# A change to a kernel

A Trainium2 kernel in Tile for eight cores. Each change is traced through the code before it is run; then its result is given, and at the end why.

## The inputs

From the reference program:

~~~python
D_MODEL = 1024
BATCH = 1
SEQ = 1024
DEPTH = 1
HEAD_DIM = 64
SWA_HEADS = 8
SWA_KV_HEADS = 2
SWA_WINDOW = 128
DSA_HEADS = 8
DSA_KV_RANK = 128
IDX_HEADS = 8
IDX_DIM = 64
IDX_TOPK_MAX = 256
DSA_QBLOCK = 128
REL_BUCKETS = 32
REL_MAX_DIST = 128
N_SELF_HEADS = SWA_HEADS + DSA_HEADS
MEM_LEN = 256
MEM_HEADS = 4
MEM_HEAD_DIM = D_MODEL // MEM_HEADS
D_FF = 4 * D_MODEL
DN_ALPHA = (2.0 * DEPTH) ** 0.25
DN_BETA = (8.0 * DEPTH) ** -0.25
LN_EPS = 1e-5
NEG_INF = -1e30
IN_SPLITS = (SWA_HEADS * HEAD_DIM,
             SWA_KV_HEADS * HEAD_DIM,
             SWA_KV_HEADS * HEAD_DIM,
             DSA_HEADS * HEAD_DIM,
             DSA_KV_RANK,
             IDX_HEADS * IDX_DIM,
             IDX_DIM,
             IDX_HEADS)
D_IN = sum(IN_SPLITS)
MIX_WIDTH = (SWA_HEADS + DSA_HEADS) * HEAD_DIM
kernel_name = "hybrid_swa_sink_dsa_deepnorm_block"
~~~

The reference program's inputs, by name, type and shape, before any split over the cores:

~~~text
x: bfloat16 [1, 1024, 1024]
mem: bfloat16 [1, 256, 1024]
ln_emb_g: bfloat16 [1024]
ln_emb_b: bfloat16 [1024]
w_in: bfloat16 [1, 1024, 1992]
b_in: bfloat16 [1, 1992]
swa_sinks: bfloat16 [1, 8]
dsa_kv_norm_g: bfloat16 [1, 128]
dsa_w_uk: bfloat16 [1, 8, 128, 64]
dsa_w_uv: bfloat16 [1, 8, 128, 64]
idx_k_ln_g: bfloat16 [1, 64]
idx_k_ln_b: bfloat16 [1, 64]
rel_bias: bfloat16 [32, 16]
w_o: bfloat16 [1, 1024, 1024]
b_o: bfloat16 [1, 1024]
ln1_g: bfloat16 [1, 1024]
ln1_b: bfloat16 [1, 1024]
xa_wq: bfloat16 [1, 1024, 1024]
xa_bq: bfloat16 [1, 1024]
xa_wkv: bfloat16 [1, 1024, 2048]
xa_bkv: bfloat16 [1, 2048]
xa_wo: bfloat16 [1, 1024, 1024]
xa_bo: bfloat16 [1, 1024]
ln2_g: bfloat16 [1, 1024]
ln2_b: bfloat16 [1, 1024]
w_up: bfloat16 [1, 1024, 4096]
b_up: bfloat16 [1, 4096]
w_down: bfloat16 [1, 4096, 1024]
b_down: bfloat16 [1, 1024]
ln3_g: bfloat16 [1, 1024]
ln3_b: bfloat16 [1, 1024]
~~~

## The kernel

This version passes the check below. Parts that the changes do not touch are left out, as marked.

~~~python
import math
import numpy as np
import ml_dtypes
import concourse.bass as bass
from concourse import mybir
BF = mybir.dt.bfloat16
F32 = mybir.dt.float32
AF = mybir.ActivationFunctionType
ALU = mybir.AluOpType
AX = mybir.AxisListType
NBF = ml_dtypes.bfloat16
T, D, W, DFF = 1024, 1024, 128, 4096
EPS = 1e-5
NEG = -1e30
ALPHA = 2.0 ** 0.25
RG = [list(range(8))]
TOPK = 256
WIN = 0.5 / 512
C_QA, C_KA, C_VA, C_QB, C_CB, C_IQ, C_IK = 0, 512, 640, 768, 1280, 1408, 1920
def input_shard_spec():
    four = ("core_a", "core_b")
    return {
        "mem": (None, "hbm", None),
        "xa_wq": (None, None, four),
        "xa_bq": (None, four),
        "xa_wo": (None, four, None),
    }
def _bucket(dist):
    n = np.maximum(dist, 0)
    nf = np.maximum(n, 1).astype(np.float32)
    large = 16 + (np.log(nf / np.float32(16)) / np.float32(math.log(8.0)) * np.float32(16)).astype(np.int32)
    return np.where(n < 16, n, np.minimum(large, 31))
def _tables():
    eye = np.eye(128, dtype=np.float32)
# ... lines 35 to 37 left out
    E = np.zeros((128, 8, 8, 16), np.float32)
    for i in range(8):
        for j in range(16):
            E[16 * i + j, i, :, j] = 1
    J16 = (q[:, None] % 16 == np.arange(16)[None]).astype(np.float32)
    G = (q[:, None] // 16 == np.arange(8)[None]).astype(np.float32)
    ident = eye.astype(NBF)
    stat = np.concatenate([a_hi * eye, a_lo * eye, E.reshape(128, 1024), J16, G], axis=1).astype(NBF)
    per = np.zeros((8, 128, 1024 + 256 + 1024), np.float32)
    key = (128 * np.arange(8)[:, None, None] + np.arange(8)[None, :, None] + 8 * np.arange(16)[None, None, :]).reshape(-1)
    s = key[:256]
    for r in range(8):
        OH = np.zeros((4, 32, 4, 256), np.float32)
# ... lines 51 to 54 left out
        per[r, :, 0:1024] = OH.reshape(128, 1024)
        rel = (r + 8 * (q % 16))[:, None] + 128 - s[None]
        per[r, :, 1024:1280] = np.where((rel >= 0) & (rel < W), 0, NEG)
        t = 8 * q + r
        per[r, :, 1280:2304] = np.where(key[None] <= t[:, None], 0, NEG)
    bis = np.zeros((128, 18, 2), np.float32)
    for m, N in enumerate((8, 9)):
        for n in range(N):
            h = 0.25 * 0.5 ** n
            bis[:, 9 * m + n] = (-h / 2, h / 2) if n < N - 1 else (-h - WIN * (m == 0), -WIN * (m == 0))
    return ident, stat, per.astype(NBF).reshape(8 * 128, 2304), bis.reshape(128, 36)
def kernel(tc, ins, outs):
    nc = tc.nc
# ... lines 68 to 72 left out
    d_bis = nc.inline_tensor(t_bis, name="c_bis")
    mm = nc.tensor.matmul
    dma = nc.sync.dma_start
    def gate(after, inst):
        tc.add_manual_dep(inst.ins, after.ins.name, mybir.DependencyInfo(mybir.DependencyClass.Sync, mybir.DependencyReason.DATA), reason="gate")
    def after(anchor, inst):
        tc.add_manual_dep(inst.ins, anchor.ins.name, mybir.DependencyInfo(mybir.DependencyClass.NoSync, mybir.DependencyReason.DATA), reason="order")
    import contextlib
    with contextlib.ExitStack() as es:
        per_ = es.enter_context(tc.sbuf_pool(name="persist", bufs=1))
        sm = es.enter_context(tc.sbuf_pool(name="small", bufs=2))
        ps = es.enter_context(tc.psum_pool(name="ps", bufs=1))
        def bank(name, dt=F32):
            return ps.tile([128, 512 if dt == F32 else 1024], dt, name=name, tag="b", bufs=4)
        def wide(name):
            return ps.tile([128, 1024], F32, name=name, tag="w", bufs=2)
        ident = per_.tile([128, 128], BF, name="ident")
        stat = per_.tile([128, 1304], BF, name="stat")
        aI = [stat[:, 0:128], stat[:, 128:256]]
        E = stat[:, 256:1280]
        J16 = stat[:, 1280:1296]
        G8 = stat[:, 1296:1304]
        ones = per_.tile([128, 128], BF, name="ones")
        neghalf = per_.tile([128, 1], F32, name="neghalf")
        pcol = per_.tile([128, 96], F32, name="pcol")
        nc.vector.memset(ones[:], 1.0)
        nc.vector.memset(neghalf[:], -0.5)
        AB = per_.tile([128, 8, 2176], BF, name="AB")
        xT0 = per_.tile([128, 8, 128], BF, name="xT0", tag="xT", bufs=2)
        mixT = per_.tile([128, 8, 128], BF, name="mixT")
        big = es.enter_context(tc.sbuf_pool(name="big", bufs=1))
        place = {}
        class Zone:
            def __init__(self, start, size):
                self.at, self.end = start, start + size
            def tile(self, shape, dt, name, over=None):
                if over is not None:
                    place[name] = place[over[0]] + over[1]
                    return big.tile(shape, dt, name=name, offset=place[name])
                n = int(np.prod(shape[1:])) * (4 if dt == F32 else 2)
                n = (n + 31) // 32 * 32
                t = big.tile(shape, dt, name=name, offset=self.at)
                place[name] = self.at
                self.at += n
                assert self.at <= self.end, (name, self.at, self.end)
                return t
        ZA, ZB = 66048, 64 * 1024
        za, zb = Zone(0, ZA), Zone(ZA, ZB)
        zc_ = Zone(ZA + ZB, 16384)
        brow = zb.tile([1, 1992], BF, name="brow")
        wo_sb = zc_.tile([128, 8, 1024], BF, name="wo_sb")
        x_sb = za.tile([128, 1024], BF, name="x_sb")
        wi = za.tile([128, 8, 1992], BF, name="wi")
        wA = zb.tile([128, 8, 200], BF, name="wA")
        brA = zb.tile([1, 200], BF, name="brA")
        percore = zb.tile([128, 2304], BF, name="percore")
        OH, BM, CM = percore[:, 0:1024], percore[:, 1024:1280], percore[:, 1280:2304]
        bis = zb.tile([128, 36], F32, name="bis")
        prow = za.tile([96, 128], BF, name="prow")
        prow0 = za.tile([32, 128], BF, name="prow0")
        igb = za.tile([128, 2, 64], BF, name="igb")
        b3row = per_.tile([128, 1024], BF, name="b3row")
        qa_ = nc.scalar.dma_start
        qp = nc.gpsimd.dma_start
        def rows(q, tile, dst, src):
            n = src.shape[0] // 128
            q(out=tile[dst:dst + n, :], in_=src.rearrange("(k p) -> k p", p=128))
        dma(out=x_sb[:], in_=ins["x"][0].rearrange("(p r) d -> p r d", r=8)[:, bass.ds(pid, 1), :].rearrange("p o d -> p (o d)"))
        wv = ins["w_in"][0].rearrange("(k p) n -> p k n", p=128)
        def load_wi(c0, c1):
            dma(out=wi[:, :, c0:c1], in_=wv[:, :, c0:c1])
        IQ = zb.tile([128, 8, 128], BF, name="IQ")
        QA = zb.tile([128, 8, 128], BF, name="QA")
        Sel = zb.tile([128, 8 * 144], BF, name="Sel")
        relL = zb.tile([128, 2, 528], BF, name="relL")
        negt = zb.tile([128, 128], BF, name="negt")
        ABm = zb.tile([128, 2176], BF, name="ABm")
        wuv = zb.tile([128, 8, 128], BF, name="wuv")
# ... lines 151 to 157 left out
        qp(out=brA[:, 128:200], in_=ins["b_in"][:, C_IK:1992])
        qp(out=igb[:, 0, :], in_=ins["idx_k_ln_g"][:, :].to_broadcast([128, 64]))
        qp(out=igb[:, 1, :], in_=ins["idx_k_ln_b"][:, :].to_broadcast([128, 64]))
        qp(out=brow[:], in_=ins["b_in"][:, :])
        dma(out=wA[:, :, 0:128], in_=wv[:, :, C_CB:C_CB + 128])
        dma(out=wA[:, :, 128:200], in_=wv[:, :, C_IK:1992])
        load_wi(C_KA, C_KA + 256)
        load_wi(C_IQ, C_IQ + 512)
        dma(out=stat[:], in_=d_stat[:])
        dma(out=percore[:], in_=d_per[:, :].rearrange("(r p) n -> r p n", p=128)[bass.ds(pid, 1)].rearrange("o p n -> (o p) n"))
        qp(out=bis[:], in_=d_bis[:])
        load_wi(C_QB, C_QB + 512)
        wukin = za.tile([128, 8, 64], BF, name="wukin")
        rel4 = za.tile([128, 16], BF, name="rel4")
        sink_b = za.tile([128, 2], BF, name="sink_b")
        hd = nc.sync.snap(pid // 2)
        wkv = za.tile([128, 8, 2, 256], BF, name="wkv")
        wkvv = ins["xa_wkv"][0].rearrange("(k p) (t h d) -> t p k h d", p=128, t=2, h=4)
        bkv = za.tile([1, 2, 256], BF, name="bkv")
        mem_sb = za.tile([128, 1024], BF, name="mem_sb")
        wq_sb = za.tile([128, 8, 256], BF, name="wq_sb")
        xwo = za.tile([128, 2, 1024], BF, name="xwo")
        def mem_loads(after):
            first = []
            for t in range(2):
                first.append(dma(out=wkv[:, :, t, :], in_=wkvv[t][:, :, bass.ds(hd, 1), :].rearrange("p k o d -> p k (o d)")))
                dma(out=bkv[:, t, :], in_=ins["xa_bkv"][0].rearrange("(t h d) -> t h d", t=2, h=4)[t, bass.ds(hd, 1), :])
            gate(after, first[0])
            dma(out=mem_sb[:], in_=ins["mem"][0])
            dma(out=wq_sb[:], in_=ins["xa_wq"][0].rearrange("(k p) n -> p k n", p=128))
            dma(out=xwo[:], in_=ins["xa_wo"][0].rearrange("(k p) n -> p k n", p=128))
        def late_loads(after):
            gate(after, dma(out=wukin[:], in_=ins["dsa_w_uk"][0].rearrange("a c d -> c a d")))
            load_wi(C_QA, C_QA + 512)
            for jl in range(4):
                dma(out=rel4[32 * jl:32 * jl + 32, :], in_=ins["rel_bias"][:, :])
            dma(out=sink_b[:, 0:1], in_=ins["swa_sinks"][0].unsqueeze(1).unsqueeze(1).to_broadcast([8, 16, 1]))
            dma(out=sink_b[:, 1:2], in_=ins["rel_bias"][31, 8:16].unsqueeze(1).unsqueeze(1).to_broadcast([8, 16, 1]))
            rows(dma, prow, 64, ins["xa_bq"][0])
            for g in range(2):
                for t in range(2):
                    dma(out=wo_sb[64 * g:64 * g + 64, 4 * t:4 * t + 4, :],
                        in_=ins["w_o"][0, 512 * t + 256 * g:512 * t + 256 * g + 256, :].rearrange("(a d) n -> d a n", d=64))
            for g in range(2):
                dma(out=wuv[:, 4 * g:4 * g + 4, 64 * g:64 * g + 64], in_=ins["dsa_w_uv"][0, 4 * g:4 * g + 4].rearrange("a c d -> c a d"))
            rows(dma, prow, 0, ins["ln1_g"][0])
            rows(dma, prow, 8, ins["ln1_b"][0])
            rows(dma, prow, 16, ins["ln2_g"][0])
            rows(dma, prow, 24, ins["ln2_b"][0])
            rows(dma, prow, 32, ins["b_up"][0])
            for n, k in enumerate(("b_o", "xa_bo", "b_down")):
                dma(out=b3row[32 * n:32 * n + 1, :], in_=ins[k][:, :])
        def warm(n, anchor, src):
            wb = bank("wb")
            for _ in range(n):
                i_ = mm(wb[:], lhsT=ident[:], rhs=src, start=True, stop=True)
                if anchor is not None:
                    after(anchor, i_)
            return i_
        def stats_of(srcs, eps=EPS):
            st = sm.tile([128, len(srcs), 6], F32, name="st")
            for n, s_ in enumerate(srcs):
                nc.vector.bn_stats(st[:, n, :], s_)
            mv = sm.tile([128, 2], F32, name="mv")
            nc.vector.bn_aggr(mv[:], st[:])
            ve = sm.tile([128, 1], F32, name="ve")
            nc.vector.tensor_scalar(ve[:], mv[:, 1:2], eps, None, ALU.add)
            rs = sm.tile([128, 1], F32, name="rs")
            nc.gpsimd.tensor_tensor(rs[:], ve[:], neghalf[:], ALU.pow)
            return mv, rs
        def normalize_T(src, gcol, bcol, xT):
            mv, rs = stats_of([src[:, 0:512], src[:, 512:1024]])
            nm = sm.tile([128, 1], F32, name="nm")
            nc.vector.tensor_scalar(nm[:], mv[:, 0:1], rs[:], -1.0, ALU.mult, ALU.mult)
            z = sm.tile([128, 1024], BF, name="z", tag="pp", bufs=3)
            nc.vector.tensor_scalar(z[:, 0:512], src[:, 0:512], mv[:, 0:1], rs[:], ALU.subtract, ALU.mult)
            nc.scalar.activation(z[:, 512:1024], src[:, 512:1024], AF.Identity, bias=nm[:], scale=rs[:])
            pts = [bank("ptz", BF), bank("ptz", BF)]
            for k in range(8):
                lt = nc.tensor.transpose(pts[k // 4][:, (k % 4) * 128:(k % 4 + 1) * 128], z[:, k * 128:(k + 1) * 128], ident[:])
            for kk in range(4):
                for h in range(2):
# ... lines 240 to 245 left out
            return lt
        def residual_bias(y, xT, bias):
            for c in range(2):
                mm(y[:, c * 512:(c + 1) * 512], lhsT=ones[32 * bias:32 * bias + 1, :], rhs=b3row[32 * bias:32 * bias + 1, c * 512:(c + 1) * 512], start=True, stop=False)
            for k in range(8):
                for a in aI:
                    mm(y[:, k * 128:(k + 1) * 128], lhsT=xT[:, k, :], rhs=a, start=False, stop=False)
        identf = zb.tile([128, 128], F32, name="identf")
        nc.vector.tensor_copy(identf[:], ident[:])
        pc0 = zb.tile([128, 32], F32, name="pc0")
# ... lines 256 to 258 left out
        xL0 = zb.tile([128, 8, 128], BF, name="xL0")
        t32 = zb.tile([128, 8, 128], F32, name="t32")
        z32 = zb.tile([128, 1024], F32, name="z32")
        w0 = warm(8, None, x_sb[:, 0:512])
        mv, rs = stats_of([x_sb[:, 0:512], x_sb[:, 512:1024]])
        nm = sm.tile([128, 1], F32, name="nm")
# ... lines 265 to 289 left out
        mm(pa[:, 0:200], lhsT=ones[0:1, 0:128], rhs=brA[0:1, :], start=True, stop=False)
        for n, xx in enumerate(xs):
            for k in range(8):
                mm(pa[:, 0:200], lhsT=xx[:, k, :], rhs=wA[:, k, :], start=False, stop=(n == 1 and k == 7))
        zc = za.tile([128, 512], BF, name="zc")
        ik32 = za.tile([128, 2, 64], F32, name="ik32")
        mv, rs = stats_of([pa[:, 128:192]])
        nc.vector.scalar_tensor_tensor(ik32[:, 0, :], pa[:, 128:192], mv[:, 0:1], igb[:, 0, :], ALU.subtract, ALU.mult)
        nc.vector.scalar_tensor_tensor(ik32[:, 1, :], ik32[:, 0, :], rs[:], igb[:, 1, :], ALU.mult, ALU.add)
        ikv = ik32[:, 1, :].unsqueeze(1).to_broadcast([128, 2, 64])
        zk = zc[:, 0:256].rearrange("p (l t d) -> p l t d", l=2, t=2)
        nc.vector.tensor_copy(zk[:, 0], ikv)
        nc.vector.tensor_tensor(zk[:, 1], ikv, zk[:, 0], ALU.subtract)
        pz = bank("pz", BF)
        mine1 = za.tile([128, 256], BF, name="mine1")
        mine2 = za.tile([128, 3, 128], BF, name="mine2")
        nc.tensor.transpose(pz[:, 0:128], zc[:, 0:128], ident[:])
        nc.tensor.transpose(pz[:, 128:256], zc[:, 128:256], ident[:])
        m1 = nc.vector.tensor_copy(mine1[:], pz[:, 0:256])
        ev1 = zb.tile([128, 8, 256], BF, name="ev1")
        ev2 = zb.tile([128, 8, 384], BF, name="ev2")
        def allgather(dst, src):
            with tc.collective(replica_groups=RG, shared_outs=[dst], sems=1) as cc:
                (recv,) = cc.sems
                cc.remote_dma_broadcast_einops(dst, src, remote_sem=recv, repeat="R p f -> S p R f")
                cc.wait_inc(recv, 16, acquire=[dst])
        allgather(ev1[:], mine1[:])
        mem_loads(m1)
        sq = sm.tile([128, 128], F32, name="sq")
        ss = sm.tile([128, 1], F32, name="ss")
        nc.scalar.activation(sq[:], pa[:, 0:128], AF.Square, accum_out=ss[:])
        ve2 = sm.tile([128, 1], F32, name="ve2")
        nc.vector.tensor_scalar(ve2[:], ss[:], 1.0 / 128, EPS, ALU.mult, ALU.add)
        rs2 = sm.tile([128, 1], F32, name="rs2")
        nc.gpsimd.tensor_tensor(rs2[:], ve2[:], neghalf[:], ALU.pow)
        nc.scalar.activation(zc[:, 256:384], pa[:, 0:128], AF.Identity, scale=rs2[:])
        nc.tensor.transpose(pz[:, 256:384], zc[:, 256:384], ident[:])
        nc.scalar.mul(mine2[:, 0, :], pz[:, 256:384], pc0[:, 16:17])
        sgn = za.tile([128, 8], F32, name="sgn")
        aiw = za.tile([128, 8], F32, name="aiw")
        nc.vector.tensor_scalar(sgn[:], pa[:, 192:200], 0.0, 2.0, ALU.is_ge, ALU.mult)
        nc.vector.tensor_scalar(sgn[:], sgn[:], -1.0, None, ALU.add)
        nc.vector.tensor_tensor(aiw[:], pa[:, 192:200], sgn[:], ALU.mult)
        def proj_T(out, col):
            mm(out, lhsT=brow[0:1, col:col + 128], rhs=ones[0:1, 0:128], start=True, stop=False)
            for k in range(8):
                mm(out, lhsT=wi[:, k, col:col + 128], rhs=xT0[:, k, :], start=False, stop=k == 7)
        pk = bank("pk")
        proj_T(pk[:, 0:128], C_KA)
        proj_T(pk[:, 128:256], C_VA)
        m2 = nc.scalar.copy(mine2[:, 1:3, :], pk[:, 0:256].rearrange("p (t n) -> p t n", t=2))
        allgather(ev2[:], mine2[:].rearrange("p t n -> p (t n)"))
        late_loads(m2)
        def proj_heads(col):
            out = bank("pq")
            for a in range(4):
                o = out[:, a * 128:(a + 1) * 128]
                mm(o, lhsT=brow[0:1, col + a * 128:col + a * 128 + 128], rhs=ones[0:1, 0:128], start=True, stop=False)
                for k in range(8):
                    mm(o, lhsT=wi[:, k, col + a * 128:col + a * 128 + 128], rhs=xT0[:, k, :], start=False, stop=k == 7)
            return out
        def by_head(t):
            return t[:].rearrange("p i (h j) -> p h i j", j=16)
        pi = bank("pi")
        mm(pi[:], lhsT=ones[0:1, 0:128], rhs=brow[0:1, C_IQ:C_IQ + 512], start=True, stop=False)
        for n, xx in enumerate(xs):
            for k in range(8):
                mm(pi[:], lhsT=xx[:, k, :], rhs=wi[:, k, C_IQ:C_IQ + 512], start=False, stop=(n == 1 and k == 7))
        q32 = zb.tile([128, 8, 64], F32, name="q32")
        qhl = zb.tile([128, 8, 2, 64], BF, name="qhl")
        for hh in range(2):
            hs = slice(4 * hh, 4 * hh + 4)
            nc.vector.tensor_tensor(q32[:, hs], pi[:, 256 * hh:256 * hh + 256].rearrange("p (h d) -> p h d", d=64), aiw[:, hs].unsqueeze(2).to_broadcast([128, 4, 64]), ALU.mult)
            nc.vector.tensor_copy(qhl[:, hs, 0, :], q32[:, hs])
            nc.vector.tensor_tensor(qhl[:, hs, 1, :], q32[:, hs], qhl[:, hs, 0, :], ALU.subtract)
            pqt = bank("pqt", BF)
            for h in range(4):
                last_t = nc.tensor.transpose(pqt[:, h * 128:(h + 1) * 128], qhl[:, 4 * hh + h].rearrange("p l d -> p (l d)"), ident[:])
            nc.scalar.copy(by_head(IQ)[:, 4 * hh:4 * hh + 4], pqt[:, 0:512].rearrange("p (a i j) -> p a i j", a=4, j=16))
        Wq = za.tile([128, 8, 16], BF, name="Wq")
        nc.vector.tensor_tensor(Wq[:], sgn[:].unsqueeze(2).to_broadcast([128, 8, 16]), J16.unsqueeze(1).to_broadcast([128, 8, 16]), ALU.mult)
        pw = bank("pw")
        mm(pw[:, 0:8], lhsT=Wq[:].rearrange("p h j -> p (h j)"), rhs=G8, start=True, stop=True)
        iwT = za.tile([128, 8], F32, name="iwT")
        nc.vector.tensor_copy(iwT[:], pw[:, 0:8])
        nc.vector.tensor_tensor(Sel[:].rearrange("p (i x) -> p i x", x=144)[:, :, 0:16],
                                J16.unsqueeze(1).to_broadcast([128, 8, 16]), iwT[:].unsqueeze(2).to_broadcast([128, 8, 16]), ALU.mult)
        def keys(ev, off, k0, nk):
            v = ev.rearrange("p R f -> p R f")[:, :, off:off + 128].rearrange("p R (i j) -> p i R j", j=16)
            return v[:, k0:k0 + nk]
        sc_ps = wide("sc_ps")
        for c in range(2):
            after(last_t, mm(sc_ps[:, c * 512:(c + 1) * 512], lhsT=ident[:], rhs=CM[:, c * 512:(c + 1) * 512], start=True, stop=False))
        lo = sm.tile([128, 1], F32, name="lo")
        hi2 = sm.tile([128, 2], F32, name="hi2")
        for c in range(2):
            for i in range(4 * c, 8):
                nk = min(4, i + 1 - 4 * c)
                pd = bank("pd")
                m = nk * 128
                for l in range(2):
                    mm(pd[:, 0:m], lhsT=IQ[:, i, :], rhs=keys(ev1[:], 128 * l, 4 * c, nk), start=l == 0, stop=l == 1)
                R = sm.tile([128, 2, 512], BF, name="R", tag="pp", bufs=3)
                nc.scalar.activation(R[:, 0, 0:m], pd[:, 0:m], AF.Relu)
                nc.vector.scalar_tensor_tensor(R[:, 1, 0:m], pd[:, 0:m], 0.0, R[:, 0, 0:m], ALU.max, ALU.subtract)
                for l in range(2):
                    last_sc = mm(sc_ps[:, c * 512:c * 512 + m], lhsT=Sel[:, 128 * i:128 * i + 128], rhs=R[:, l, 0:m],
                       start=False, stop=(i == 7 and l == 1))
            if c == 0:
                nc.vector.tensor_reduce(lo[:], sc_ps[:, 0:256], AX.X, ALU.min)
                nc.vector.tensor_scalar(lo[:], lo[:], -1e29, None, ALU.max)
            nc.vector.tensor_reduce(hi2[:, c:c + 1], sc_ps[:, 512 * c:512 * c + 512], AX.X, ALU.max)
        rng = sm.tile([128, 1], F32, name="rng")
        nc.vector.tensor_scalar(rng[:], hi2[:, 0:1], hi2[:, 1:2], lo[:], ALU.max, ALU.subtract)
        inv = sm.tile([128, 1], F32, name="inv")
        nc.vector.tensor_scalar(rng[:], rng[:], 2.0, 1e-30, ALU.mult, ALU.max)
        nc.vector.reciprocal(inv[:], rng[:])
        nlo = sm.tile([128, 1], F32, name="nlo")
        nc.vector.tensor_scalar(nlo[:], lo[:], inv[:], -1.0, ALU.mult, ALU.mult)
        y1s = zb.tile([128, 1024], BF, name="y1s", over=("xL0", 0))
        nc.vector.tensor_scalar(y1s[:, 0:512], sc_ps[:, 0:512], inv[:], nlo[:], ALU.mult, ALU.add)
        nc.scalar.activation(y1s[:, 512:1024], sc_ps[:, 512:1024], AF.Identity, bias=nlo[:], scale=inv[:])
        sc = zb.tile([128, 1024], F32, name="sc", over=("z32", 0))
        nc.scalar.activation(sc[:], sc_ps[:], AF.Identity, bias=nlo[:], scale=inv[:])
        junk = zb.tile([128, 1024], BF, name="junk", over=("q32", 0))
        def bisect(y, m, n_iter):
            cand = 0.25
            for n in range(n_iter):
                cnt = sm.tile([128, 1], F32, name="cnt")
                nc.vector.tensor_scalar(junk[:], y[:], cand if n == 0 else cand[:], 0.5 - TOPK, ALU.is_ge, ALU.add, accum_out=cnt[:])
                pr = sm.tile([128, 2], F32, name="pr")
                tb = bis[:, 18 * m + 2 * n:18 * m + 2 * n + 2]
                nc.vector.tensor_scalar(pr[:], tb, cand if n == 0 else cand[:], None, ALU.add)
                cand = sm.tile([128, 1], F32, name="cand")
                nc.vector.tensor_scalar(cand[:], cnt[:], pr[:, 0:1], pr[:, 1:2], ALU.max, ALU.min)
            return cand
        base = bisect(y1s, 0, 8)
        y2s = zb.tile([128, 1024], BF, name="y2s", over=("qhl", 0))
        nc.vector.tensor_scalar(y2s[:], sc[:], base[:], 128.0, ALU.subtract, ALU.mult)
        thr = bisect(y2s, 1, 9)
        Mk = zb.tile([128, 1024], BF, name="Mk", over=("xL0", 0))
        nc.vector.tensor_scalar(Mk[:], y2s[:], thr[:], NEG, ALU.is_lt, ALU.mult)
        ppb = bank("ppb", BF)
        nc.tensor.transpose(ppb[:, 0:96], prow[:], ident[0:96, 0:96])
        nc.scalar.copy(pcol[:], ppb[:, 0:96])
        memT = za.tile([128, 8, 128], BF, name="memT", over=("x_sb", 0))
        pt = bank("ptm", BF)
        for k in range(8):
            nc.tensor.transpose(pt[:, k * 128:(k + 1) * 128], mem_sb[:, k * 128:(k + 1) * 128], ident[:])
        nc.scalar.copy(memT[:].rearrange("p k n -> p (k n)"), pt[:])
        pkv = bank("pkv")
        for t in range(2):
            for db in range(2):
# ... lines 443 to 446 left out
        kvT = za.tile([128, 4, 128], BF, name="kvT")
        nc.scalar.copy(kvT[:].rearrange("p t n -> p (t n)"), pkv[:])
        wqT = za.tile([128, 2, 1024], BF, name="wqT")
        for db in range(2):
            pt = bank("ptw", BF)
            for k in range(8):
                nc.tensor.transpose(pt[:, k * 128:(k + 1) * 128], wq_sb[:, k, db * 128:db * 128 + 128], ident[:])
            nc.scalar.copy(wqT[:, db, :], pt[:])
        for c in range(2):
            pA = bank("pA")
            for kk in range(4):
                for db in range(2):
# ... lines 459 to 464 left out
        bqc = za.tile([128, 2], BF, name="bqc")
# ... lines 466 to 474 left out
        wukT = za.tile([128, 4, 128], BF, name="wukT")
        nc.scalar.copy(wukT[:], puk[:, 0:512].rearrange("p (a n) -> p a n", a=4))
        pqb = proj_heads(C_QB)
        qbT = za.tile([128, 4, 128], BF, name="qbT")
        nc.scalar.mul(qbT[:], pqb[:].rearrange("p (a n) -> p a n", a=4), 0.125)
        QL = zb.tile([128, 8, 128], BF, name="QL")
# ... lines 481 to 490 left out
        for tb in range(2):
# ... lines 492 to 495 left out
        sink = zb.tile([128, 2], F32, name="sink")
        nc.gpsimd.tensor_copy(sink[:], sink_b[:])
        nrel = zb.tile([128, 1], F32, name="nrel")
        nc.gpsimd.tensor_scalar(nrel[:], sink[:, 1:2], -1.0, None, ALU.mult)
        Bs = zb.tile([128, 256], BF, name="Bs")
        Bd = zb.tile([128, 256], BF, name="Bd")
        pb = bank("pb")
        for tb in range(2):
            for g in range(4):
                mm(pb[:, 256 * tb:256 * tb + 256], lhsT=relL[:, tb, 128 * g:128 * g + 128], rhs=OH[:, 256 * g:256 * g + 256], start=g == 0, stop=g == 3 and tb == 1)
            if tb == 0:
                mm(pb[:, 0:256], lhsT=ident[:], rhs=BM, start=False, stop=True)
        nc.scalar.copy(Bs[:], pb[:, 0:256])
        nc.scalar.activation(Bd[:], pb[:, 256:512], AF.Identity, bias=nrel[:])
        ctok = zb.tile([128, 8, 128], BF, name="ctok")
        vtok = zb.tile([128, 8, 128], BF, name="vtok")
        cT = zb.tile([128, 8, 128], BF, name="cT", over=("t32", 0))
        vT = zb.tile([128, 8, 128], BF, name="vT", over=("t32", 2048))
        for dst, off in ((cT, 0), (vT, 256)):
            nc.scalar.copy(dst[:].rearrange("p i (R j) -> p i R j", j=16), keys(ev2[:], off, 0, 8))
        for dst, src in ((ctok, cT), (vtok, vT)):
            pt = bank("ptk", BF)
            for kb in range(8):
                nc.tensor.transpose(pt[:, kb * 128:(kb + 1) * 128], src[:, kb, :], ident[:])
            nc.scalar.copy(dst[:].rearrange("p k n -> p (k n)"), pt[:])
        for hf in range(2):
            pls = wide("pls")
            plv = pls[:].rearrange("p (i n) -> p i n", n=256)
            for ii in range(4):
                i = 4 * hf + ii
                lq = QA[:, i, :]
                if i == 0:
                    after(last_sc, mm(plv[:, 0, 0:128], lhsT=ident[:], rhs=negt[:], start=True, stop=True))
                    mm(plv[:, 0, 128:256], lhsT=lq, rhs=keys(ev2[:], 128, 0, 1), start=True, stop=False)
                    mm(plv[:, 0, 128:256], lhsT=ident[:], rhs=Bs[:, 128:256], start=False, stop=True)
                else:
                    mm(plv[:, ii], lhsT=lq, rhs=keys(ev2[:], 128, i - 1, 2), start=True, stop=False)
                    mm(plv[:, ii], lhsT=ident[:], rhs=Bs[:], start=False, stop=True)
            nm4 = sm.tile([128, 4], F32, name="nm4")
            nc.vector.tensor_reduce(nm4[:], plv, AX.X, ALU.max)
            nc.vector.tensor_scalar(nm4[:], nm4[:], sink[:, 0:1], -1.0, ALU.max, ALU.mult)
            den = sm.tile([128, 4], F32, name="den4")
            pS = sm.tile([128, 4, 256], BF, name="pS", tag="pp", bufs=3)
            for ii in range(4):
                nc.scalar.activation(pS[:, ii, :], plv[:, ii], AF.Exp, bias=nm4[:, ii:ii + 1], accum_out=den[:, ii:ii + 1])
            es4 = sm.tile([128, 4], F32, name="es4")
            nc.scalar.activation(es4[:], nm4[:], AF.Exp, bias=sink[:, 0:1])
            nc.vector.tensor_tensor(den[:], den[:], es4[:], ALU.add)
            rc = sm.tile([128, 4], F32, name="rc4")
            nc.vector.reciprocal(rc[:], den[:])
            nc.gpsimd.tensor_tensor(pS[:], pS[:], rc[:].unsqueeze(2).to_broadcast([128, 4, 256]), ALU.mult)
            pt = bank("pts", BF)
            for n in range(8):
                nc.tensor.transpose(pt[:, n * 128:(n + 1) * 128], pS[:, n // 2, 128 * (n % 2):128 * (n % 2) + 128], ident[:])
            pST = sm.tile([128, 1024], BF, name="pST", tag="ppT")
            nc.scalar.copy(pST[:], pt[:])
            po = bank("po")
            for ii in range(4):
                i = 4 * hf + ii
                kbs = (i - 1, i) if i else (0,)
                for n, kb in enumerate(kbs):
                    c = 2 * ii + (kb - i + 1)
                    mm(po[:, ii * 128:(ii + 1) * 128], lhsT=vtok[:, kb, :], rhs=pST[:, c * 128:(c + 1) * 128], start=n == 0, stop=n == len(kbs) - 1)
            pov = po[:].rearrange("p (i h j) -> p h i j", i=4, h=8)
            for g in range(2):
                nc.scalar.copy(mixT[64 * g:64 * g + 64, 0:4, 64 * hf:64 * hf + 64].rearrange("p a (i j) -> p a i j", j=16),
                               pov[64 * g:64 * g + 64, 4 * g:4 * g + 4])
        olat = zb.tile([128, 8, 128], BF, name="olat")
        po = None
        for i in reversed(range(8)):
            n = (i + 1) * 128
# ... lines 567 to 576 left out
            nm = sm.tile([128, 1], F32, name="nmd")
            nc.vector.tensor_reduce(nm[:], pl[:, 0:n], AX.X, ALU.max, negate=True)
            den = sm.tile([128, 1], F32, name="dend")
            pD = sm.tile([128, 1024], BF, name="pD", tag="pp", bufs=3)
            nc.scalar.activation(pD[:, 0:n], pl[:, 0:n], AF.Exp, bias=nm[:], accum_out=den[:])
            rc = sm.tile([128, 1], F32, name="rcd")
            nc.vector.reciprocal(rc[:], den[:])
            nc.gpsimd.tensor_scalar(pD[:, 0:n], pD[:, 0:n], rc[:], None, ALU.mult)
            pt = bank("ptd", BF)
            for kb in range(i + 1):
                nc.tensor.transpose(pt[:, kb * 128:(kb + 1) * 128], pD[:, kb * 128:(kb + 1) * 128], ident[:])
            pDT = sm.tile([128, 1024], BF, name="pDT", tag="ppT")
            if i % 2 == 0:
                nc.scalar.copy(pDT[:, 0:n], pt[:, 0:n])
            else:
                nc.vector.tensor_copy(pDT[:, 0:n], pt[:, 0:n])
            if i % 4 == 3:
                po = bank("pod")
            for kb in range(i + 1):
                mm(po[:, (i % 4) * 128:(i % 4 + 1) * 128], lhsT=ctok[:, kb, :], rhs=pDT[:, kb * 128:(kb + 1) * 128], start=kb == 0, stop=kb == i)
            if i % 4 == 0:
                hf = i // 4
                nc.vector.tensor_copy(olat[:, :, 64 * hf:64 * hf + 64].rearrange("p h (i j) -> p h i j", j=16),
                                      po[:].rearrange("p (i h j) -> p h i j", i=4, h=8))
        pu = bank("pu")
        for a in range(4):
            for g in range(2):
                mm(pu[:, a * 128:(a + 1) * 128], lhsT=wuv[:, 4 * g + a, :], rhs=olat[:, 4 * g + a, :], start=g == 0, stop=g == 1)
        nc.vector.tensor_copy(mixT[:, 4:8, :], pu[:].rearrange("p (a n) -> p a n", a=4))
        up = per_
        print("zones", za.at, zb.at - ZA)
        za2, zb2 = Zone(0, ZA), Zone(ZA, ZB)
        wup = [za2.tile([128, 8, 512], BF, name=f"wup{c}") for c in range(8)]
        uv_ = ins["w_up"][0].rearrange("(k p) n -> p k n", p=128)
        for c in range(8):
            dma(out=wup[c][:], in_=uv_[:, :, c * 512:(c + 1) * 512])
        up = za2
        wdn = [zb2.tile([128, 4, 1024], BF, name=f"wdn{c}") for c in range(8)]
        dv_ = ins["w_down"][0].rearrange("(k p) n -> p k n", p=128)
        for c in range(8):
            dma(out=wdn[c][:], in_=dv_[:, 4 * c:4 * c + 4, :])
        y = wide("y1")
        residual_bias(y, xT0, 0)
# ... lines 620 to 623 left out
        xT1 = per_.tile([128, 8, 128], BF, name="xT1", tag="xT", bufs=2)
# ... lines 625 to 632 left out
        nm4 = sm.tile([128, 4], F32, name="nm4")
        den = sm.tile([128, 4], F32, name="den4")
        rc = sm.tile([128, 4], F32, name="rc4")
        pX = per2.tile([128, 1024], BF, name="pX")
        pXT = per2.tile([128, 1024], BF, name="pXT")
# ... lines 638 to 654 left out
        xT2 = per_.tile([128, 8, 128], BF, name="xT2", tag="xT", bufs=2)
# ... lines 656 to 658 left out
        g3b = zc2.tile([128, 2, 1024], BF, name="g3b")
        dma(out=g3b[:, 0, :], in_=ins["ln3_g"][:, :].to_broadcast([128, 1024]))
        dma(out=g3b[:, 1, :], in_=ins["ln3_b"][:, :].to_broadcast([128, 1024]))
        hT = zc2.tile([128, 32, 128], BF, name="hT")
        for c in range(8):
            pu = bank("pup")
            rl = sm.tile([128, 512], BF, name="rl", bufs=2)
# ... lines 666 to 677 left out
        t3 = big.tile([128, 1024], F32, name="t3", offset=16384)
        fin = big.tile([128, 1024], BF, name="fin", offset=20480)
        nc.vector.scalar_tensor_tensor(t3[:], y[:], mv[:, 0:1], g3b[:, 0, :], ALU.subtract, ALU.mult)
        nc.vector.scalar_tensor_tensor(fin[:], t3[:], rs[:], g3b[:, 1, :], ALU.mult, ALU.add)
        allf = big.tile([128, 8, 1024], BF, name="allf", offset=0)
# ... lines 683 to 687 left out
~~~

## The check

Each version is built for the chip and then run in the instruction-level simulator with its race detector on. The run must end, and the outputs must be finite and agree with the reference within bounds. A version can fail by a data race, a semaphore race, a deadlock, NaN or inf, wrong values, a read of memory that it has not written, or a refusal by the build. The simulator fills memory that was never written with NaN and refuses most reads of bytes that still belong to an earlier tile. Tile gives a tile its slot at its first write; tiles of one tag take their slots in the order in which the code first writes them, while other ready work may be reordered; a deadlock over slots is found when the kernel is built.

## Change 1, to the kernel above

~~~diff
--- before.py
+++ after.py
@@ -5,6 +5,7 @@
 from concourse import mybir
 BF = mybir.dt.bfloat16
 F32 = mybir.dt.float32
+F16 = mybir.dt.float16
 AF = mybir.ActivationFunctionType
 ALU = mybir.AluOpType
 AX = mybir.AxisListType
@@ -15,7 +16,7 @@
 ALPHA = 2.0 ** 0.25
 RG = [list(range(8))]
 TOPK = 256
-WIN = 0.5 / 512
+WIN = 2.0 ** -13
 C_QA, C_KA, C_VA, C_QB, C_CB, C_IQ, C_IK = 0, 512, 640, 768, 1280, 1408, 1920
 def input_shard_spec():
     four = ("core_a", "core_b")
@@ -58,10 +59,10 @@
         t = 8 * q + r
         per[r, :, 1280:2304] = np.where(key[None] <= t[:, None], 0, NEG)
     bis = np.zeros((128, 18, 2), np.float32)
-    for m, N in enumerate((8, 9)):
+    for m, N in enumerate((11, 7)):
         for n in range(N):
             h = 0.25 * 0.5 ** n
-            bis[:, 9 * m + n] = (-h / 2, h / 2) if n < N - 1 else (-h - WIN * (m == 0), -WIN * (m == 0))
+            bis[:, 11 * m + n] = (-h / 2, h / 2) if n < N - 1 else (-h - WIN * (m == 0), -WIN * (m == 0))
     return ident, stat, per.astype(NBF).reshape(8 * 128, 2304), bis.reshape(128, 36)
 def kernel(tc, ins, outs):
     nc = tc.nc
@@ -140,7 +141,7 @@
         dma(out=x_sb[:], in_=ins["x"][0].rearrange("(p r) d -> p r d", r=8)[:, bass.ds(pid, 1), :].rearrange("p o d -> p (o d)"))
         wv = ins["w_in"][0].rearrange("(k p) n -> p k n", p=128)
         def load_wi(c0, c1):
-            dma(out=wi[:, :, c0:c1], in_=wv[:, :, c0:c1])
+            return dma(out=wi[:, :, c0:c1], in_=wv[:, :, c0:c1])
         IQ = zb.tile([128, 8, 128], BF, name="IQ")
         QA = zb.tile([128, 8, 128], BF, name="QA")
         Sel = zb.tile([128, 8 * 144], BF, name="Sel")
@@ -166,7 +167,6 @@
         dma(out=stat[:], in_=d_stat[:])
         dma(out=percore[:], in_=d_per[:, :].rearrange("(r p) n -> r p n", p=128)[bass.ds(pid, 1)].rearrange("o p n -> (o p) n"))
         qp(out=bis[:], in_=d_bis[:])
-        load_wi(C_QB, C_QB + 512)
         wukin = za.tile([128, 8, 64], BF, name="wukin")
         rel4 = za.tile([128, 16], BF, name="rel4")
         sink_b = za.tile([128, 2], BF, name="sink_b")
@@ -177,17 +177,17 @@
         mem_sb = za.tile([128, 1024], BF, name="mem_sb")
         wq_sb = za.tile([128, 8, 256], BF, name="wq_sb")
         xwo = za.tile([128, 2, 1024], BF, name="xwo")
-        def mem_loads(after):
+        def mem_loads():
             first = []
             for t in range(2):
                 first.append(dma(out=wkv[:, :, t, :], in_=wkvv[t][:, :, bass.ds(hd, 1), :].rearrange("p k o d -> p k (o d)")))
                 dma(out=bkv[:, t, :], in_=ins["xa_bkv"][0].rearrange("(t h d) -> t h d", t=2, h=4)[t, bass.ds(hd, 1), :])
-            gate(after, first[0])
             dma(out=mem_sb[:], in_=ins["mem"][0])
             dma(out=wq_sb[:], in_=ins["xa_wq"][0].rearrange("(k p) n -> p k n", p=128))
             dma(out=xwo[:], in_=ins["xa_wo"][0].rearrange("(k p) n -> p k n", p=128))
-        def late_loads(after):
-            gate(after, dma(out=wukin[:], in_=ins["dsa_w_uk"][0].rearrange("a c d -> c a d")))
+        def late_loads(anchor):
+            gate(anchor, load_wi(C_QB, C_QB + 512))
+            dma(out=wukin[:], in_=ins["dsa_w_uk"][0].rearrange("a c d -> c a d"))
             load_wi(C_QA, C_QA + 512)
             for jl in range(4):
                 dma(out=rel4[32 * jl:32 * jl + 32, :], in_=ins["rel_bias"][:, :])
@@ -207,6 +207,7 @@
             rows(dma, prow, 32, ins["b_up"][0])
             for n, k in enumerate(("b_o", "xa_bo", "b_down")):
                 dma(out=b3row[32 * n:32 * n + 1, :], in_=ins[k][:, :])
+        mem_loads()
         def warm(n, anchor, src):
             wb = bank("wb")
             for _ in range(n):
@@ -314,7 +315,7 @@
                 cc.remote_dma_broadcast_einops(dst, src, remote_sem=recv, repeat="R p f -> S p R f")
                 cc.wait_inc(recv, 16, acquire=[dst])
         allgather(ev1[:], mine1[:])
-        mem_loads(m1)
+        late_loads(m1)
         sq = sm.tile([128, 128], F32, name="sq")
         ss = sm.tile([128, 1], F32, name="ss")
         nc.scalar.activation(sq[:], pa[:, 0:128], AF.Square, accum_out=ss[:])
@@ -334,12 +335,6 @@
             mm(out, lhsT=brow[0:1, col:col + 128], rhs=ones[0:1, 0:128], start=True, stop=False)
             for k in range(8):
                 mm(out, lhsT=wi[:, k, col:col + 128], rhs=xT0[:, k, :], start=False, stop=k == 7)
-        pk = bank("pk")
-        proj_T(pk[:, 0:128], C_KA)
-        proj_T(pk[:, 128:256], C_VA)
-        m2 = nc.scalar.copy(mine2[:, 1:3, :], pk[:, 0:256].rearrange("p (t n) -> p t n", t=2))
-        allgather(ev2[:], mine2[:].rearrange("p t n -> p (t n)"))
-        late_loads(m2)
         def proj_heads(col):
             out = bank("pq")
             for a in range(4):
@@ -366,6 +361,11 @@
             for h in range(4):
                 last_t = nc.tensor.transpose(pqt[:, h * 128:(h + 1) * 128], qhl[:, 4 * hh + h].rearrange("p l d -> p (l d)"), ident[:])
             nc.scalar.copy(by_head(IQ)[:, 4 * hh:4 * hh + 4], pqt[:, 0:512].rearrange("p (a i j) -> p a i j", a=4, j=16))
+        pk = bank("pk")
+        proj_T(pk[:, 0:128], C_KA)
+        proj_T(pk[:, 128:256], C_VA)
+        m2 = nc.scalar.copy(mine2[:, 1:3, :], pk[:, 0:256].rearrange("p (t n) -> p t n", t=2))
+        allgather(ev2[:], mine2[:].rearrange("p t n -> p (t n)"))
         Wq = za.tile([128, 8, 16], BF, name="Wq")
         nc.vector.tensor_tensor(Wq[:], sgn[:].unsqueeze(2).to_broadcast([128, 8, 16]), J16.unsqueeze(1).to_broadcast([128, 8, 16]), ALU.mult)
         pw = bank("pw")
@@ -406,27 +406,27 @@
         nc.vector.reciprocal(inv[:], rng[:])
         nlo = sm.tile([128, 1], F32, name="nlo")
         nc.vector.tensor_scalar(nlo[:], lo[:], inv[:], -1.0, ALU.mult, ALU.mult)
-        y1s = zb.tile([128, 1024], BF, name="y1s", over=("xL0", 0))
+        y1s = zb.tile([128, 1024], F16, name="y1s", over=("xL0", 0))
         nc.vector.tensor_scalar(y1s[:, 0:512], sc_ps[:, 0:512], inv[:], nlo[:], ALU.mult, ALU.add)
         nc.scalar.activation(y1s[:, 512:1024], sc_ps[:, 512:1024], AF.Identity, bias=nlo[:], scale=inv[:])
         sc = zb.tile([128, 1024], F32, name="sc", over=("z32", 0))
         nc.scalar.activation(sc[:], sc_ps[:], AF.Identity, bias=nlo[:], scale=inv[:])
-        junk = zb.tile([128, 1024], BF, name="junk", over=("q32", 0))
+        junk = zb.tile([128, 1024], F16, name="junk", over=("q32", 0))
         def bisect(y, m, n_iter):
             cand = 0.25
             for n in range(n_iter):
                 cnt = sm.tile([128, 1], F32, name="cnt")
-                nc.vector.tensor_scalar(junk[:], y[:], cand if n == 0 else cand[:], 0.5 - TOPK, ALU.is_ge, ALU.add, accum_out=cnt[:])
+                ci = nc.vector.tensor_scalar(junk[:], y[:], cand if n == 0 else cand[:], 0.5 - TOPK, ALU.is_ge, ALU.add, accum_out=cnt[:])
                 pr = sm.tile([128, 2], F32, name="pr")
-                tb = bis[:, 18 * m + 2 * n:18 * m + 2 * n + 2]
-                nc.vector.tensor_scalar(pr[:], tb, cand if n == 0 else cand[:], None, ALU.add)
+                tb = bis[:, 22 * m + 2 * n:22 * m + 2 * n + 2]
+                after(ci, nc.vector.tensor_scalar(pr[:], tb, cand if n == 0 else cand[:], None, ALU.add))
                 cand = sm.tile([128, 1], F32, name="cand")
                 nc.vector.tensor_scalar(cand[:], cnt[:], pr[:, 0:1], pr[:, 1:2], ALU.max, ALU.min)
             return cand
-        base = bisect(y1s, 0, 8)
-        y2s = zb.tile([128, 1024], BF, name="y2s", over=("qhl", 0))
-        nc.vector.tensor_scalar(y2s[:], sc[:], base[:], 128.0, ALU.subtract, ALU.mult)
-        thr = bisect(y2s, 1, 9)
+        base = bisect(y1s, 0, 11)
+        y2s = zb.tile([128, 1024], F16, name="y2s", over=("qhl", 0))
+        nc.vector.tensor_scalar(y2s[:], sc[:], base[:], 1024.0, ALU.subtract, ALU.mult)
+        thr = bisect(y2s, 1, 7)
         Mk = zb.tile([128, 1024], BF, name="Mk", over=("xL0", 0))
         nc.vector.tensor_scalar(Mk[:], y2s[:], thr[:], NEG, ALU.is_lt, ALU.mult)
         ppb = bank("ppb", BF)
@@ -532,17 +532,19 @@
                     mm(plv[:, ii], lhsT=lq, rhs=keys(ev2[:], 128, i - 1, 2), start=True, stop=False)
                     mm(plv[:, ii], lhsT=ident[:], rhs=Bs[:], start=False, stop=True)
             nm4 = sm.tile([128, 4], F32, name="nm4")
-            nc.vector.tensor_reduce(nm4[:], plv, AX.X, ALU.max)
-            nc.vector.tensor_scalar(nm4[:], nm4[:], sink[:, 0:1], -1.0, ALU.max, ALU.mult)
+            with tc.high_priority():
+                nc.vector.tensor_reduce(nm4[:], plv, AX.X, ALU.max)
+                nc.vector.tensor_scalar(nm4[:], nm4[:], sink[:, 0:1], -1.0, ALU.max, ALU.mult)
             den = sm.tile([128, 4], F32, name="den4")
             pS = sm.tile([128, 4, 256], BF, name="pS", tag="pp", bufs=3)
             for ii in range(4):
                 nc.scalar.activation(pS[:, ii, :], plv[:, ii], AF.Exp, bias=nm4[:, ii:ii + 1], accum_out=den[:, ii:ii + 1])
             es4 = sm.tile([128, 4], F32, name="es4")
             nc.scalar.activation(es4[:], nm4[:], AF.Exp, bias=sink[:, 0:1])
-            nc.vector.tensor_tensor(den[:], den[:], es4[:], ALU.add)
             rc = sm.tile([128, 4], F32, name="rc4")
-            nc.vector.reciprocal(rc[:], den[:])
+            nc.gpsimd.tensor_tensor(den[:], den[:], es4[:], ALU.add)
+            with tc.high_priority():
+                nc.vector.reciprocal(rc[:], den[:])
             nc.gpsimd.tensor_tensor(pS[:], pS[:], rc[:].unsqueeze(2).to_broadcast([128, 4, 256]), ALU.mult)
             pt = bank("pts", BF)
             for n in range(8):
@@ -581,23 +583,28 @@
             nc.scalar.activation(pD[:, 0:n], pl[:, 0:n], AF.Exp, bias=nm[:], accum_out=den[:])
             rc = sm.tile([128, 1], F32, name="rcd")
             nc.vector.reciprocal(rc[:], den[:])
-            nc.gpsimd.tensor_scalar(pD[:, 0:n], pD[:, 0:n], rc[:], None, ALU.mult)
+            rcB = sm.tile([128, 128], F32, name="rcB")
+            nc.gpsimd.tensor_copy(rcB[:], rc[:].to_broadcast([128, 128]))
             pt = bank("ptd", BF)
             for kb in range(i + 1):
                 nc.tensor.transpose(pt[:, kb * 128:(kb + 1) * 128], pD[:, kb * 128:(kb + 1) * 128], ident[:])
             pDT = sm.tile([128, 1024], BF, name="pDT", tag="ppT")
-            if i % 2 == 0:
+            if i not in (6, 3):
                 nc.scalar.copy(pDT[:, 0:n], pt[:, 0:n])
             else:
                 nc.vector.tensor_copy(pDT[:, 0:n], pt[:, 0:n])
             if i % 4 == 3:
                 po = bank("pod")
+                pr_ = bank("prc")
             for kb in range(i + 1):
                 mm(po[:, (i % 4) * 128:(i % 4 + 1) * 128], lhsT=ctok[:, kb, :], rhs=pDT[:, kb * 128:(kb + 1) * 128], start=kb == 0, stop=kb == i)
+            nc.tensor.transpose(pr_[:, (i % 4) * 128:(i % 4 + 1) * 128], rcB[:], identf[:])
             if i % 4 == 0:
                 hf = i // 4
-                nc.vector.tensor_copy(olat[:, :, 64 * hf:64 * hf + 64].rearrange("p h (i j) -> p h i j", j=16),
-                                      po[:].rearrange("p (i h j) -> p h i j", i=4, h=8))
+                rcT = sm.tile([128, 512], F32, name="rcT", bufs=1)
+                nc.scalar.copy(rcT[:], pr_[:])
+                nc.vector.tensor_tensor(olat[:, :, 64 * hf:64 * hf + 64].rearrange("p h (i j) -> p h i j", j=16),
+                                        po[:].rearrange("p (i h j) -> p h i j", i=4, h=8), rcT[:].rearrange("p (i h j) -> p h i j", i=4, h=8), ALU.mult)
         pu = bank("pu")
         for a in range(4):
             for g in range(2):
~~~

### Trace

1. The diff, in order.
- `F16` is a new dtype name. `WIN` goes from 2^-10 to 2^-13.
- The `bis` table splits 11/7 instead of 8/9, and its stride changes from 9 to 11.
- `load_wi` returns its DMA. The QB load moves into `late_loads`.
- `mem_loads` loses its gate and is called early. `late_loads` gates on `m1`.
- The `pk` projections and the `ev2` allgather move behind the IQ transposes.
- `y1s`, `junk` and `y2s` become F16 with scale 1024. An order edge is added between `ci` and the `pr` add.
- The window attention gets `high_priority`, and its `den` add moves to GpSimd.
- The sparse loop no longer scales `pD`. It adds `rcB`, bank `prc` and `rcT`, and scales in the `olat` write. The copy engine choice changes.

2. Table indices. 11 + 7 = 18 rows fill `bis`. `22 * m + 2 * n` reaches 22 + 12 = 34 for m=1, n=6, ending at 36, the tile's width. For m=0, n=10 it is 20:22, so the two halves do not overlap. Closed by `bis.reshape(128, 36)`.

3. Does the two-level search still bracket the threshold?
- The y1 range is [0, 0.5] since `rng` is doubled. Steps h/2 run from 2^-3 (n=0) through 2^-8 (n=5) to 2^-12 (n=9).
- At n=10, h = 2^-12 and the result is the lower end of an interval 2^-12 wide, less WIN.
- Half an F16 ulp in [0.25, 0.5) is 2^-13, which equals WIN. The true threshold therefore lies within 2^-12 + 2·2^-13 = 2^-11 above `base`; times 1024 this is 0.5, the domain of the second search.
- Seven trips end at h = 0.25/64 = 2^-8, which is 2^-18 in y. The old pair gave 2^-10/128 = 2^-17. The new search is finer, so the selection does not get coarser.

4. Does F16 hold the masked entries?
- `CM` carries -1e30 into `sc_ps`. Rows with t < 255 have a masked key among columns 0:256, so `lo` is clamped to -1e29. Then `inv` is about 5e-30, live scores become 0.5 and masked ones -4.5. `y2s` is about 512 and -4608, within F16.
- Rows with t from 255 to 1022 have a real `lo`. With a range of a few units, a masked score becomes about -1e29, beyond F16, so the stored value is -inf if the conversion overflows. The same happens in `y2s`. The Trainium skill does not say whether this conversion saturates.
- Consumers: `ALU.is_ge` against `cand` gives 0, and `ALU.is_lt` against `thr` gives 1, so `Mk` becomes -1e30. No subtraction of two infinities occurs: `y2s` is formed from `sc`, which stays F32 and finite, and `base` is finite because `cnt` sums comparison results. No NaN can arise and the output stays finite. A simulator that objects to every intermediate inf would stop here. This remains the main risk.

5. `junk` sits over `q32`, 8·64·4 = 2048 bytes, and needs 1024·2 = 2048. `y1s` and `Mk` share `xL0`'s place (2048 bytes); `Mk` is written after `thr`, long after the last `y1s` read. `accum_out=cnt[:]` is F32. The `after(ci, ...)` edge joins two Vector instructions in code order, and `ci` waits for nothing that needs this trip's `pr`, so it forms no cycle here. `after` there is the helper, not a parameter.

6. Moved loads. QA is columns 0:512, KA/VA 512:768, QB 768:1280, CB 1280:1408, IQ 1408:1920. Late writes of QA and QB do not touch the columns that the later `pk` reads. Their readers, `proj_heads(C_QB)` and the QA projection, come after `late_loads(m1)`. `wkv`, `bkv`, `mem_sb`, `wq_sb` and `xwo` have bump offsets in `za`, with no earlier printed owner. `hd` is snapped before `mem_loads()`. Dropping the gate only lets them start sooner.

7. Moved `pk` and `ev2`. `mine2[:, 0]` is written by `nc.scalar.mul` and `mine2[:, 1:3]` by `m2`, both traced before the collective. The wait travels with it inside `allgather`. `ev2`'s first printed readers, the `keys(ev2[:], ...)` copies, are later. Tag `b` now sees pa, pz, pi, pqt, pqt, pk, pw. The last readers of `pa` (`aiw`) and `pz` (the `mine2` mul) need none of the later banks, so four slots suffice.

8. Window attention. GpSimd adds `den` and `es4`, both SBUF tiles, so its lack of PSUM access is respected. `rc` has been declared before its write. `nm4` has two slots and three writes in code order. High priority cannot lift the reduce above `pls`, which it reads.

9. Banks in the sparse loop, tag `b`, 4 slots.
- Trip i=7: first writes are `ptd`, `pod`, `prc`. Trip 6 takes the fourth slot or the freed one; trips 5 and 4 reuse `ptd` slots.
- Trip i=3: `pod` and `prc` from i=7 may still be held. `ptd` takes one slot; the new `pod` and `prc` wait at worst for the `olat` write of i=4, which needs only older work.
- Trip i=0 closes the second group. No cycle arises. Lines 567 to 576 are left out; the printed banks leave two slots beside `pod` and `prc`.

10. Values and operands. `rcB[p, c] = rc[p]`, so the transpose puts `rc[query]` in every partition at column query, in block `i % 4`, exactly as `po` is laid out with `(i h j)`. The transpose is F32 into an F32 bank; the skill's PSUM page says transposes write the input dtype uncast. `identf` is written early from `ident`; no printed `over` names it, and `wdn`, which reuses that zone, is written after the loop in code order. The final multiply takes `po` from PSUM and `rcT` from SBUF, so only one tensor input is in PSUM. Unscaled exponentials are at most 1, so `pD` in BF is safe. `rcB` has two slots freed by the PE transpose; `rcT` has one, freed by the multiply before i=0's copy.

11. Space, in bytes per partition.
- Persist: 256 + 2624 + 256 + 32 + 384 + 34816 + 4096 + 2048 + 2048 = 46560. Big: 66048 + 65536 + 16384 = 147968.
- Small before: pp 6144, ppT 4096, rl 2048, sq 1024, narrow tags about 1536, together 14848.
- Added: `rcB` 2·512 = 1024 and `rcT` 2048, together 3072.
- Total 212448 against about 208 KiB. About 400 remain. The printed tiles fit; left-out tiles could alter the sum, and nothing printed shows them doing so.

12. Weighing. No ordering, slot or index fault was found. The riskiest access is the F16 write of `y1s` and `y2s`, where masked scores leave the range; `ALU.is_ge` and `ALU.is_lt` turn them into 0 and 1 before anything spreads. The second risk is the thin space margin. The forecast is a pass, with an intermediate inf as the chief alternative and a space refusal behind it.

Verdict before the run: it passes the check (chance of passing: 63 in 100).

### Result

The version produced NaN or inf.

~~~text
concourse.bass_interp.WorkerFailure: Worker process crashed during simulation: 1 (exit code 1), 2 (exit code 1), 3 (exit code 1), 4 (exit code 1), 5 (exit code 1), 6 (exit code 1), 7 (exit code 1), 8 (exit code 1)
Worker 1 raised bass_rust.NonfiniteError: y1s_500 has 37152 nonfinite elements, 28.3447265625%
(The other workers' errors are in this exception's `raised`, and on stderr.)
~~~

## Why change 1 failed

Another version passed the same check. Against the failing version:

~~~diff
--- before.py
+++ after.py
@@ -407,10 +407,12 @@
         nlo = sm.tile([128, 1], F32, name="nlo")
         nc.vector.tensor_scalar(nlo[:], lo[:], inv[:], -1.0, ALU.mult, ALU.mult)
         y1s = zb.tile([128, 1024], F16, name="y1s", over=("xL0", 0))
-        nc.vector.tensor_scalar(y1s[:, 0:512], sc_ps[:, 0:512], inv[:], nlo[:], ALU.mult, ALU.add)
-        nc.scalar.activation(y1s[:, 512:1024], sc_ps[:, 512:1024], AF.Identity, bias=nlo[:], scale=inv[:])
         sc = zb.tile([128, 1024], F32, name="sc", over=("z32", 0))
-        nc.scalar.activation(sc[:], sc_ps[:], AF.Identity, bias=nlo[:], scale=inv[:])
+        for c in range(2):
+            cs = slice(512 * c, 512 * c + 512)
+            nc.scalar.activation(sc[:, cs], sc_ps[:, cs], AF.Identity, bias=nlo[:], scale=inv[:])
+            nc.vector.tensor_scalar(y1s[:, cs], sc[:, cs], -1.0, None, ALU.max)
+        nc.gpsimd.tensor_scalar(sc[:], sc[:], -1.0, None, ALU.max)
         junk = zb.tile([128, 1024], F16, name="junk", over=("q32", 0))
         def bisect(y, m, n_iter):
             cand = 0.25
~~~

The fault is the F16 storage of masked scores. `CM` puts `NEG` (-1e30) into `sc_ps`. A row with t of 255 or more has no masked key in columns 0:256, so `lo` is a real score, `inv` is of ordinary size, and masked entries stay near -1e30 · `inv`, far beyond F16's 65504. Both writes into `y1s` then produce -inf.

The count confirms it. For r = 0 these are q = 32 to 127 (t = 8q), each with 1023 - 8q masked keys: 96·1023 - 8·7632 = 37152, or 28.34% of 131072.

In the kernel before change 1 `y1s` and `y2s` were BF, whose exponent range holds such values.

The repair writes F32 `sc` first, then forms `y1s` from it with `-1.0, None, ALU.max`. The GpSimd clamp of `sc` does the same for `y2s`, whose values then stay above about -1536. This removes the overflow. At least 256 live scores reach `lo`, so nothing below -1 can be selected in these rows. The rule comes from the message: the simulator rejects a nonfinite element of an intermediate tile that later comparisons read.

On a chip only the checker objects (not run): `ALU.is_ge` gives 0 and `ALU.is_lt` gives 1 for -inf or for a saturated value, so `Mk` is the same.

The trace in hindsight. Step 4 reached the overflow, the affected rows and the harmless consumers, then closed on "the output stays finite". It assumed that only outputs count, although the check lists "NaN or inf" as a failure without limiting it to the outputs; it even wrote "A simulator that objects to every intermediate inf would stop here" and left that as a risk. Step 12 ranked it as the chief alternative instead of the forecast.

The printed code showed it: `NEG = -1e30`, `lo` taken from `sc_ps[:, 0:256]`, and `y1s` in F16 make the overflow certain in every row with t from 255 to 1022 (t = 1023 has no masked key). Whether the conversion saturates and whether intermediate tiles are checked were the open points, and the message answers both for the simulator.

Step 3's "The y1 range is [0, 0.5]" is loose: `lo` is the minimum of the first 256 columns only, so later live scores may fall below 0, harmlessly. The thin space margin of step 11 is no fault: the passing version keeps those tiles.

To carry over. When a tile that receives values masked with -1e30 changes from BF to F16, compute the scaled masked value for a row whose scale is ordinary and compare it with 65504. An intermediate inf stops this check even if later comparisons would absorb it.
